# A change to a kernel

A Trainium2 kernel in raw Bass. Each change is traced through the code before it is run; then its result is given, and at the end why.

## The inputs

From the reference program:

~~~python
D_MODEL = 1024
BATCH = 1
SEQ = 256
DEPTH = 2
GRID_W = 64
HEAD_DIM = 64
NORM_EPS = 1e-6
RW_HEADS = 8
RW_DIM = RW_HEADS * HEAD_DIM
DECAY_RANK = 64
ICLR_RANK = 64
GATE_RANK = 128
RWKV_GN_EPS = 64e-5
RW_IN = 3 * RW_DIM + DECAY_RANK + ICLR_RANK + GATE_RANK
ATT_HEADS = 8
ATT_KV_HEADS = 2
ATT_DIM = ATT_HEADS * HEAD_DIM
ATT_KV_DIM = ATT_KV_HEADS * HEAD_DIM
ATT_IN = ATT_DIM + 2 * ATT_KV_DIM
Q_BLOCK = 128
ROPE_THETA = 10000.0
E_IN = RW_IN + ATT_IN
GLA_HEADS = 4
GLA_DK = D_MODEL // 2
GLA_DV = D_MODEL
GLA_DKH = GLA_DK // GLA_HEADS
GLA_DVH = GLA_DV // GLA_HEADS
GLA_GATE_RANK = 16
GLA_GATE_NORM = 16.0
GLA_CHUNK = 64
O_IN = 2 * GLA_DK + GLA_DV + GLA_GATE_RANK + GLA_DV
D_FF = 2816
N_EXPERTS = 8
TOP_K = 2
D_FF_EXPERT = 3584
MOE_BLOCK = 128
N_EVEN = (DEPTH + 1) // 2
N_ODD = DEPTH // 2
kernel_name = 'hybrid_rwkv7_gqa_gla_moe_encoder'
~~~

The reference program's inputs, by name, type and shape:

~~~text
x: float32 [1, 256, 1024]
e_norm1: float32 [1, 1024]
e_w_in: float32 [1, 1024, 2560]
e_shift_mu: float32 [1, 1792]
e_w0_f: float32 [1, 512]
e_w_up_f: float32 [1, 64, 512]
e_w0_b: float32 [1, 512]
e_w_up_b: float32 [1, 64, 512]
e_a0_f: float32 [1, 512]
e_a_up_f: float32 [1, 64, 512]
e_a0_b: float32 [1, 512]
e_a_up_b: float32 [1, 64, 512]
e_g_up: float32 [1, 128, 512]
e_k_k: float32 [1, 512]
e_k_a: float32 [1, 512]
e_r_k: float32 [1, 512]
e_gn_w: float32 [1, 512]
e_gn_b: float32 [1, 512]
e_q_norm: float32 [1, 64]
e_k_norm: float32 [1, 64]
e_w_out: float32 [1, 1024, 1024]
e_norm2: float32 [1, 1024]
e_ffn_gate: float32 [1, 1024, 2816]
e_ffn_up: float32 [1, 1024, 2816]
e_ffn_down: float32 [1, 2816, 1024]
o_norm1: float32 [1, 1024]
o_w_in: float32 [1, 1024, 3088]
o_gate_up_f: float32 [1, 16, 512]
o_gate_bias_f: float32 [1, 512]
o_gate_up_b: float32 [1, 16, 512]
o_gate_bias_b: float32 [1, 512]
o_out_norm: float32 [1, 256]
o_w_out: float32 [1, 1024, 1024]
o_norm2: float32 [1, 1024]
o_router: float32 [1, 1024, 8]
o_exp_gate: float32 [1, 8, 1024, 3584]
o_exp_up: float32 [1, 8, 1024, 3584]
o_exp_down: float32 [1, 8, 3584, 1024]
~~~

## The kernel

This version passes the check below. Parts that the changes do not touch are left out, as marked.

~~~python
import concourse.bass as bass
from concourse import mybir
from contextlib import ExitStack
import numpy as np
D, S = 1024, 256
P = 128
KT = D // P
TT = S // P
HD = 64
RW = 512
RT = RW // P
C = 64
# ... lines 13 to 17 left out
E = 8
FE = 3584
FET = FE // P
CAP = 96
# ... lines 22 to 25 left out
GROUP = 3
# ... lines 27 to 64 left out
W_LO = W_HI + 2 * GROUP * D
N_SCRATCH = W_LO + 2 * GROUP * D
TOP = 229344
# ... lines 68 to 71 left out
def program(nc, io):
# ... lines 73 to 76 left out
    mul, add, sub = ALU.mult, ALU.add, ALU.subtract
# ... lines 78 to 80 left out
    def sem(name):
        return ctx.enter_context(nc.semaphore(name))
    with ctx:
        ring = sb("ring", [P, RING, GROUP * D])
        xT = sb("xT", [P, KT, S])
# ... lines 86 to 91 left out
        ps = [ctx.enter_context(nc.psum_tensor(f"bank{i}", [P, 512], f32)) for i in range(8)]
# ... lines 93 to 101 left out
        def area(at, *shape):
            n = int(np.prod(shape))
            v = scratch[:, at:at + n]
            if len(shape) == 1:
                return v
            names = "abcde"[:len(shape)]
            return v.rearrange(f"p ({' '.join(names)}) -> p {' '.join(names)}", **dict(zip(names, shape)))
        def two(b, n=2):
            return ps[b][:, :].rearrange("p (a b) -> p a b", a=n)
        def parts(name, at, shape):
            return tuple(nc.alloc_sbuf_tensor_at(f"{name}_{part}", [P] + shape, f32r, offset=TOP - 4 * (N_SCRATCH - a))
                         for part, a in zip(("high", "low"), at))
        x_split = parts("x", (X_HI, X_LO), [KT, S])
        w_split = parts("w", (W_HI, W_LO), [2, GROUP * D])
        def high_part(dst, src):
            return nc.scalar.activation(dst, src, ACT.Copy)
        def low_part(dst, src, high):
            return nc.vector.tensor_tensor(dst, src, high.bitcast(f32), sub)
# ... lines 120 to 123 left out
        ident = cst("ident")
        consts_loaded, rest_loaded, x_loaded = sem("consts_loaded"), sem("rest_loaded"), sem("x_loaded")
        slot_loaded = [sem(f"slot_loaded{i}") for i in range(RING)]
        back_loaded = [sem(f"back_loaded{i}") for i in range(RING)]
        front_high, back_high, front_split, back_split = (sem(n) for n in ("front_high", "back_high", "front_split", "back_split"))
        tile_done = sem("tile_done")
        x_high_ready, x_split_ready = sem("x_high_ready"), sem("x_split_ready")
        dve_order, act_order = sem("dve_order"), sem("act_order")
        squares_ready, sum_ready, rstd_ready, xn_ready = (sem(n) for n in ("squares_ready", "sum_ready", "rstd_ready", "xn_ready"))
# ... lines 133 to 141 left out
        def load_group(sp, g, src):
# ... lines 143 to 146 left out
            else:
                sp.dma_start(ring[:, g % RING, 0:2 * D], src[:, 0:2 * D]).then_inc(slot_loaded[g % RING], 16)
                sp.dma_start(ring[:, g % RING, 2 * D:], src[:, 2 * D:]).then_inc(back_loaded[g % RING], 16)
# ... lines 150 to 161 left out
        def split_high(act, g, free=None):
# ... lines 163 to 165 left out
            for n in range(GROUP):
                high_part(piece(w_split[0], g % 2, n), piece(ring, g % RING, n)).then_inc(back_high if n == 2 else front_high, 1)
# ... lines 168 to 178 left out
        def x_high(act, src, pairs=range(4), ready=None):
            for j in pairs:
                if ready:
                    ready(j)
                high_part(x_split[0][:, 2 * j:2 * j + 2], src[:, 2 * j:2 * j + 2]).then_inc(x_high_ready, 1)
        def x_low(dve, m, src, pairs=range(4), before=0):
            for i, j in enumerate(pairs):
                dve.wait_ge(x_high_ready, 4 * m + before + i + 1)
                two_tiles = slice(2 * j, 2 * j + 2)
                low_part(x_split[1][:, two_tiles], src[:, two_tiles], x_split[0][:, two_tiles]).then_inc(x_split_ready, 1)
# ... lines 189 to 204 left out
        def norm_scale(dve, n, gain):
            dve.wait_ge(rstd_ready, n + 1)
            for k in range(KT):
                nc.vector.scalar_tensor_tensor(xn[:, k], xT[:, k], par(gain, k), rstd[:, :], mul, mul).then_inc(xn_ready, 1)
        def norm_scale_split(dve, n, gain, m):
            dve.wait_ge(rstd_ready, n + 1)
            for j in range(4):
                for k in (2 * j, 2 * j + 1):
                    nc.vector.scalar_tensor_tensor(xn[:, k], xT[:, k], par(gain, k), rstd[:, :], mul, mul).then_inc(xn_ready, 1)
# ... lines 214 to 228 left out
        x_transposed, xT_ready, proj_copied = (sem(n) for n in ("x_transposed", "xT_ready", "proj_copied"))
        with nc.Block(no_gpsimd_drain=True) as block:
            @block.sync
            def _(sp):
                for t in range(TT):
                    sp.dma_start(x_tok[:, t], io["x"][t * P:(t + 1) * P, :]).then_inc(x_loaded, 16)
                first = CONST["cos"][0]
                sp.dma_start(const[:, 0:first], io["const"][:, 0:first]).then_inc(consts_loaded, 16)
                sp.dma_start(param[:, :], io["param"]).then_inc(consts_loaded, 16)
                for g in range(RING):
                    load_group(sp, g, stream[g])
                    if g == 1:
                        sp.dma_start(const[:, first:], io["const"][:, first:]).then_inc(rest_loaded, 16)
                        sp.dma_start(small[:, :], io["small"]).then_inc(rest_loaded, 16)
                load_ahead(sp, G_IN0, G_IN0 + N_IN0 - 1)
            @block.tensor
            def _(pe):
# ... lines 246 to 275 left out
            def _(act):
                act.wait_ge(consts_loaded, 32)
                split_high(act, 0)
                norm_rstd(act, 0)
                x_high(act, xn, ready=xn_pair(act, 0))
                split_high(act, 1)
                for j in range(10):
                    g = (2 * j + 1) // GROUP + 2
                    if g < N_IN0 and g > (2 * j - 1) // GROUP + 2:
                        split_high(act, g, GROUP * (g - 1))
                    act.wait_ge(tile_done, 2 * j + 2)
                    if j < 7:
                        dst = proj[:, 2 * j:2 * j + 2, 1:S + 1]
                    elif j < 9:
                        dst = qk[:, 2 * (j - 7):2 * (j - 7) + 2]
                    else:
                        nc.scalar.activation(qk[:, 4], ps[j % 4][:, 0:S], ACT.Copy)
                        nc.scalar.activation(v_tok.rearrange("p t n -> p (t n)"), ps[j % 4][:, S:2 * S], ACT.Copy)
                        break
                    nc.scalar.activation(dst, two(j % 4), ACT.Copy).then_inc(proj_copied, 1)
            @block.vector
            def _(dve):
                dve.wait_ge(consts_loaded, 32)
                for j in range(4):
                    dve.wait_ge(x_transposed, j + 1)
                    nc.vector.tensor_copy(xT[:, 2 * j:2 * j + 2], two(j)).then_inc(xT_ready, 1)
                dve.wait_ge(xT_ready, 4)
                norm_squares(dve, 0, squares0)
                split_low(dve, 0)
                norm_scale_split(dve, 0, "e_norm1", 0)
                split_low(dve, 1)
                dve_then(dve, nc.vector.memset(proj[:, :, 0:1], 0.0))
                dve_then(dve, nc.vector.memset(proj[:, :, S + 1:S + 2], 0.0))
                for j in range(7):
                    g = (2 * j + 1) // GROUP + 2
                    if g < N_IN0 and g > (2 * j - 1) // GROUP + 2:
                        split_low(dve, g)
                    dve.wait_ge(proj_copied, j + 1)
                    pair = proj[:, 2 * j:2 * j + 2]
                    dve_then(dve, nc.vector.tensor_tensor(shift_sum, pair[:, :, 0:S], pair[:, :, 2:S + 2], add))
                    dve_then(dve, nc.vector.scalar_tensor_tensor(shift_sum, shift_sum, 0.5, pair[:, :, 1:S + 1], mul, sub))
                    for i in range(2):
                        dve_then(dve, nc.vector.scalar_tensor_tensor(shifted[2 * j + i], shift_sum[:, i], par("mu", 2 * j + i),
                                                                     pair[:, i, 1:S + 1], mul, add))
# ... lines 320 to 323 left out
        (qk_sq_ready, qk_sum_ready, qk_rstd_ready, qk_normed, rotated, rope_ready, scores_ready, max_ready, exp_ready,
         probs_ready, probs_turned, turned_copied, heads_ready, heads_copied) = (
            sem(n) for n in ("qk_sq_ready", "qk_sum_ready", "qk_rstd_ready", "qk_normed", "rotated", "rope_ready", "scores_ready",
# ... lines 327 to 347 left out
        (low_ready, ranks_ready, sig_ready, kk_sq_ready, kk_sum_ready, kk_floor_ready, kk_scale_ready, gate_done, gate_copied,
         run_ready, scales_ready, bonus_in, bonus_sum) = (
            sem(n) for n in ("low_ready", "ranks_ready", "sig_ready", "kk_sq_ready", "kk_sum_ready", "kk_floor_ready",
                             "kk_scale_ready", "gate_done", "gate_copied", "run_ready", "scales_ready", "bonus_in", "bonus_sum"))
        kk_sq, kk_scale = run[:, 0], run[:, 1]
        with nc.Block(no_gpsimd_drain=True) as block:
            @block.vector
            def _(dve):
# ... lines 356 to 372 left out
                nc.vector.tensor_tensor(rope_flat, rope_flat, sq_qk, add).then_inc(rope_ready, 1)
# ... lines 374 to 443 left out
            def _(act):
# ... lines 445 to 462 left out
                for n in range(2):
                    nc.scalar.activation(halves(gate, n), two(6 + n), ACT.Copy).then_inc(gate_copied, 1)
# ... lines 465 to 472 left out
                def copy_turned(u):
# ... lines 474 to 476 left out
                    nc.scalar.activation(probs_t[:, u % 2], two(4 + u % 2), ACT.Copy).then_inc(turned_copied, 1)
                def copy_heads(i):
                    act.wait_ge(heads_ready, 2 * i + 2)
                    nc.scalar.activation(yT[:, 4 + i], ps[6 + i % 2][:, 0:S], ACT.Copy).then_inc(heads_copied, 1)
# ... lines 481 to 501 left out
            def _(pe):
# ... lines 503 to 584 left out
        (grams_ready, grams_taken_dve, grams_taken_act, w_ready, w_copied, u_ready, u_copied, y_ready, y_taken, s_ready,
         state_ready) = (sem(n) for n in names)
        inverse_ready = [sem(f"inverse_ready{q}") for q in range(2)]
        product_ready = [sem(f"product_ready{q}") for q in range(2)]
        product_masked = [sem(f"product_masked{q}") for q in range(2)]
        blocks_ready = [sem(f"blocks_ready{q}") for q in range(2)]
# ... lines 591 to 607 left out
        with nc.Block(no_gpsimd_drain=True) as block:
            @block.tensor
            def _(pe):
# ... lines 611 to 709 left out
            def _(act):
                for s in range(0, NCH, 2):
                    for q in range(2):
                        o = slots[q]
                        for n, (name, bank) in enumerate((("MT", 1), ("Bt", 5), ("Kt", 6), ("Vt", 7))):
                            if name == "Vt" and s + q >= 2:
                                continue
                            act.wait_ge(grams_ready, gram_groups(s + q) + bank + 1)
                            if name == "MT":
                                act.wait_ge(grams_ready, gram_groups(s + q) + 3)
                                for d in range(2):
                                    last = nc.scalar.activation(o[name][:, RT * d:RT * (d + 1)], side_by_side(1 + d)[:, :, 0], ACT.Copy)
                            else:
                                last = nc.scalar.activation(o[name], bank8(bank), ACT.Copy)
                            last.then_inc(grams_taken_act, 1)
                    for r in (s, s + 1):
                        act.wait_ge(w_ready, r + 1)
                        nc.scalar.activation(W, bank8(4), ACT.Copy).then_inc(w_copied, 1)
                        act.wait_ge(u_ready, r + 1)
                        nc.scalar.activation(U, bank8(5), ACT.Copy).then_inc(u_copied, 1)
            @block.vector
            def _(dve):
# ... lines 732 to 742 left out
                for s in range(0, NCH, 2):
                    for q in range(2):
# ... lines 745 to 755 left out
                        nc.vector.tensor_tensor(o["XT"], o["XT"], eye, add).then_inc(inverse_ready[q], 1)
# ... lines 757 to 767 left out
                            nc.vector.tensor_tensor(dirs(slots[q]["P"]), dirs(bank8(4 * q)), both(f"level{LEVELS[n]}"), mul)\
# ... lines 769 to 787 left out
        (mean_ready, centred, var_ready, y_rstd_ready, gated) = (
            sem(n) for n in ("mean_ready", "centred", "var_ready", "y_rstd_ready", "gated"))
        with nc.Block(no_gpsimd_drain=True) as block:
            @block.tensor
            def _(pe):
                for n in range(2):
                    nc.tensor.matmul(ps[n][:, :], cst("headsum"), halves(yA, n), start=True, stop=True).then_inc(mean_ready, 1)
                for n in range(2):
                    pe.wait_ge(centred, n + 1)
                    nc.tensor.matmul(ps[2 + n][:, :], cst("headsum"), halves(y_sq, n), start=True, stop=True).then_inc(var_ready, 1)
            @block.scalar
            def _(act):
                split_high(act, G_OUT0)
                x_high(act, yT, (2, 3))
                for n in range(2):
                    act.wait_ge(var_ready, n + 1)
                    act_then(act, nc.scalar.activation(halves(y_rstd, n), two(2 + n), ACT.Ln, scale=1.0 / HD, bias=par("gn_eps")))
                for n in range(2):
                    nc.scalar.activation(halves(y_rstd, n), halves(y_rstd, n), ACT.Exp, scale=-0.5).then_inc(y_rstd_ready, 1)
                x_high(act, yT, (0, 1), lambda j: act.wait_ge(gated, j + 1))
            @block.vector
            def _(dve):
                for n in range(2):
                    dve.wait_ge(mean_ready, n + 1)
                    dve_then(dve, nc.vector.scalar_tensor_tensor(halves(yA, n), two(n), -1.0 / HD, halves(yA, n), mul, add))
                    nc.vector.tensor_tensor(halves(y_sq, n), halves(yA, n), halves(yA, n), mul).then_inc(centred, 1)
                split_low(dve, G_OUT0)
                x_low(dve, 1, yT, (2, 3))
                for n in range(2):
                    dve.wait_ge(y_rstd_ready, n + 1)
                    y = halves(yA, n)
                    dve_then(dve, nc.vector.tensor_tensor(y, y, halves(y_rstd, n), mul))
                    for i in (2 * n, 2 * n + 1):
                        dve_then(dve, nc.vector.tensor_scalar(yA[:, i], yA[:, i], par("gn_w", i), par("gn_b", i), mul, add))
                    dve_then(dve, nc.vector.tensor_tensor(y, y, halves(bonus, n), add))
                    nc.vector.tensor_tensor(y, y, halves(gate, n), mul).then_inc(gated, 1)
                for n in range(2):
                    x_low(dve, 1, yT, (n,), 2 + n)
        out_added = sem("out_added")
# ... lines 827 to 837 left out
        def add_out(dve, use, first_tile, squares):
            for n in range(4):
                dve.wait_ge(tile_done, first_tile + 2 * n + 2)
                x = xT[:, 2 * n:2 * n + 2]
                nc.vector.tensor_tensor(x, x, two(n), add).then_inc(out_added, 1)
                dve.wait_ge(out_added, 8 * use + n + 1)
# ... lines 844 to 848 left out
        (acc_zero, pair_done, silu_ready, product_done, hidden_high, hidden_ready, down_done) = (
            sem(n) for n in ("acc_zero", "pair_done", "silu_ready", "product_done", "hidden_high", "hidden_ready", "down_done"))
        with nc.Block(no_gpsimd_drain=True) as block:
            @block.sync
            def _(sp):
                load_ahead(sp, G_IN0 + N_IN0 - 1, G_FFN + FT)
            @block.tensor
            def _(pe):
# ... lines 857 to 886 left out
            def _(act):
                split_high(act, G_OUT0 + 1)
                split_high(act, G_OUT0 + 2, T_OUT0 + 3)
                def pair_high(j, i=0):
                    g = G_FFN + j
                    act.wait_ge(slot_loaded[g % RING], i * 16 + 16 * (g // RING + 1))
                    for n in range(2):
                        high_part(piece(w_split[0], g % 2, n), piece(ring, g % RING, n)).then_inc(front_high, 1)
                def down_high(j):
                    g = G_FFN + j
                    high_part(piece(w_split[0], g % 2, 2), piece(ring, g % RING, 2)).then_inc(back_high, 1)
                def hidden(t, j):
# ... lines 899 to 901 left out
                    high_part(hidden_split[0][:, j % 2], hidden_f[:, j % 2]).then_inc(hidden_high, 1)
# ... lines 903 to 922 left out
            def _(dve):
# ... lines 924 to 932 left out
                def down_low(t, j):
                    g = G_FFN + j
                    dve.wait_ge(back_high, t + (G_FFN + 1))
                    low_part(piece(w_split[1], g % 2, 2), piece(ring, g % RING, 2), piece(w_split[0], g % 2, 2)).then_inc(back_split, 1)
                def hidden(t, j):
# ... lines 938 to 940 left out
                    low_part(hidden_split[1][:, j % 2], hidden_f[:, j % 2], hidden_split[0][:, j % 2]).then_inc(hidden_ready, 1)
# ... lines 942 to 945 left out
                dve.wait_ge(out_added, 4)
# ... lines 947 to 958 left out
                for n in range(4):
                    x = xT[:, 2 * n:2 * n + 2]
                    nc.vector.tensor_tensor(x, x, two(n), add).then_inc(out_added, 1)
# ... lines 962 to 969 left out
        (gates_loaded, low1_ready, proj1_copied, low1_copied, z_ready, z_copied) = (
            sem(n) for n in ("gates_loaded", "low1_ready", "proj1_copied", "low1_copied", "z_ready", "z_copied"))
# ... lines 972 to 974 left out
        abs_ready, log_ready, run1_ready, scales1_ready, qk1_ready = (
            sem(n) for n in ("abs_ready", "log_ready", "run1_ready", "scales1_ready", "qk1_ready"))
# ... lines 977 to 980 left out
        with nc.Block(no_gpsimd_drain=True) as block:
            @block.sync
            def _(sp):
                sp.dma_start(gate_up, io["gate_up"]).then_inc(gates_loaded, 16)
                load_ahead(sp, G_FFN + FT, G_OUT1)
            @block.tensor
            def _(pe):
# ... lines 988 to 1028 left out
            def _(act):
# ... lines 1030 to 1034 left out
                nc.scalar.activation(low1[0:GRANK, :], ps[4][0:GRANK, 0:S], ACT.Copy).then_inc(low1_copied, 1)
# ... lines 1036 to 1071 left out
            def _(dve):
                dve.wait_ge(out_added, 8)
# ... lines 1074 to 1114 left out
        (outputs_zero, k1_turned, k1_copied, att_ready, att_taken, att_masked, add1_ready, states_ready, o_ready, o_sq_ready, o_rstd_ready,
         o_scaled, o_turned, mixed1) = (
            sem(n) for n in ("outputs_zero", "k1_turned", "k1_copied", "att_ready", "att_taken", "att_masked", "add1_ready", "states_ready", "o_ready",
                             "o_sq_ready", "o_rstd_ready", "o_scaled", "o_turned", "mixed1"))
        with nc.Block(no_gpsimd_drain=True) as block:
            @block.vector
            def _(dve):
# ... lines 1122 to 1137 left out
                for s in range(3):
                    for n in range(4):
# ... lines 1140 to 1143 left out
                        if s == 0:
                            nc.vector.tensor_tensor(new, two(4 + n), scale, mul).then_inc(states_ready, 1)
# ... lines 1146 to 1164 left out
            def _(act):
                for n in range(4):
                    act.wait_ge(k1_turned, n + 1)
                    nc.scalar.activation(K_tok[:, n // 2, n % 2], ps[2 + n][:, :].rearrange("p (h n) -> p h n", h=GH), ACT.Copy)\
                        .then_inc(k1_copied, 1)
                for t in range(TT):
                    for h in range(GH):
                        act.wait_ge(o_ready, 2 * t + h // 2 + 1)
                        nc.scalar.activation(o_tok[:, t, h], ps[2 * t + h // 2][:, (h % 2) * S:(h % 2 + 1) * S], ACT.Square,
                                             accum_out=o_stats[:, 0, t, h:h + 1]).then_inc(o_sq_ready, 1)
                for t in range(TT):
                    act.wait_ge(o_sq_ready, GH * TT)
                    act_then(act, nc.scalar.activation(o_stats[:, 1, t], o_stats[:, 0, t], ACT.Ln, scale=1.0 / (2 * P), bias=par("eps")))
                for t in range(TT):
                    nc.scalar.activation(o_stats[:, 1, t], o_stats[:, 1, t], ACT.Exp, scale=-0.5).then_inc(o_rstd_ready, 1)
                split_high(act, G_OUT1)
                x_high(act, yT, ready=lambda j: act.wait_ge(mixed1, j + 1))
            @block.tensor
            def _(pe):
                pe.wait_ge(qk1_ready, 2)
                for t in range(TT):
                    for d in range(2):
                        for h in range(GH):
                            for b in range(2):
                                c = slice((2 * t + b) * C, (2 * t + b + 1) * C)
                                last = nc.tensor.matmul(bank8(t)[C * b:C * (b + 1), GH * d + h], K1[:, d, h, c], Q1[:, d, h, c], start=True, stop=True)
                    last.then_inc(att_ready, 1)
                for n in range(4):
                    for h in range(GH):
                        last = nc.tensor.transpose(ps[2 + n][:, h * P:(h + 1) * P], K1[:, n % 2, h, (n // 2) * P:(n // 2 + 1) * P], ident)
# ... lines 1195 to 1213 left out
                for s in range(3):
                    for n in range(4):
                        d = n // 2
                        c = s if d == 0 else NCH - 1 - s
                        rows = slice(C * (c % 2), C * (c % 2 + 1))
# ... lines 1219 to 1229 left out
                for t in range(TT):
                    for j in range(GH):
                        pe.wait_ge(o_scaled, GH * t + j + 1)
                        for v in range(2):
                            last = nc.tensor.transpose(ps[4 + j][:, v * S + t * P:v * S + (t + 1) * P], o_tok[:, t, j, v * P:(v + 1) * P], ident)
                        if t:
                            last.then_inc(o_turned, 1)
        w_moe = io["w_moe"].rearrange("e t p n -> (e t) p n")
        N_MOE = E * FET
        def load_front(sp, tile, g, split):
            sp.wait_ge(front_split, split)
            sp.dma_start(ring[:, g % RING, 0:2 * D], w_moe[bass.ds(tile, 1), :, 0:2 * D].rearrange("a p n -> (a p) n"))\
                .then_inc(slot_loaded[g % RING], 16)
        def load_back(sp, tile, g, split):
            sp.wait_ge(back_split, split)
            sp.dma_start(ring[:, g % RING, 2 * D:], w_moe[bass.ds(tile, 1), :, 2 * D:].rearrange("a p n -> (a p) n"))\
                .then_inc(back_loaded[g % RING], 16)
        def front_high_part(act, g, n, turns):
            if n == 0:
                act.wait_ge(slot_loaded[g % RING], (turns + (g // RING + 1)) * 16)
            high_part(piece(w_split[0], g % 2, n), piece(ring, g % RING, n)).then_inc(front_high, 1)
        def back_high_part(act, g, turns):
            act.wait_ge(back_loaded[g % RING], (turns + ((g - G_MOE) // RING + 1)) * 16)
            high_part(piece(w_split[0], g % 2, 2), piece(ring, g % RING, 2)).then_inc(back_high, 1)
        def front_low_part(dve, g, n, tiles):
            dve.wait_ge(front_high, tiles * 2 + (2 * g + n + 1))
            last = low_part(piece(w_split[1], g % 2, n), piece(ring, g % RING, n), piece(w_split[0], g % 2, n))
            if n:
                last.then_inc(front_split, 1)
        def back_low_part(dve, g, tiles):
            dve.wait_ge(back_high, tiles + (g + 1))
            low_part(piece(w_split[1], g % 2, 2), piece(ring, g % RING, 2), piece(w_split[0], g % 2, 2)).then_inc(back_split, 1)
        squares3 = area(0, KT, S)
        x_tok1 = area(0, TT, D)
        logits, top_idx_f = area(11264, TT, E), area(11280, TT, E)
        top = area(11296, TT, E)
        top_idx = sb("top_idx", [P, TT, E], u32)
        gap = area(11312, 4, TT)
        chosen, weight, hot = area(11328, TT, E), area(11344, TT, E), area(11360, 2, TT, E)
# ... lines 1269 to 1276 stand in the diff
                load_ahead(sp, G_OUT1, G_MOE)
                load_front(sp, RING, G_MOE + RING, G_MOE + 1)
                load_front(sp, RING + 1, G_MOE + RING + 1, G_MOE + 2)
                load_back(sp, RING, G_MOE + RING, G_MOE + 1)
            @block.tensor
# ... lines 1282 to 1287 stand in the diff
                        last = nc.tensor.matmul(ps[4][:, t * E:(t + 1) * E], xn[:, k, t * P:(t + 1) * P], sml("router")[:, k * E:(k + 1) * E],
# ... lines 1289 to 1294 stand in the diff
                pe.wait_ge(chosen_ready, 1)
                nc.tensor.matmul(ps[5][:, 0:E], cst("before"), chosen[:, 0], start=True, stop=True)
                nc.tensor.matmul(ps[5][:, E:2 * E], cst("ones"), chosen[:, 0], start=True, stop=False)
                nc.tensor.matmul(ps[5][:, E:2 * E], cst("before"), chosen[:, 1], start=False, stop=True)
                nc.tensor.matmul(ps[5][:, 2 * E:3 * E], cst("ones"), chosen[:, 0], start=True, stop=False)
                nc.tensor.matmul(ps[5][:, 2 * E:3 * E], cst("ones"), chosen[:, 1], start=False, stop=True).then_inc(ranks1_ready, 1)
            @block.scalar
            def _(act):
                split_high(act, G_OUT1 + 1)
                split_high(act, G_OUT1 + 2, T_OUT1 + 3)
                act.wait_ge(tile_done, T_OUT1 + 2 * GROUP)
                for n in range(2):
# ... lines 1307 to 1312 stand in the diff
                nc.scalar.activation(gap[:, 1], gap[:, 0], ACT.Exp).then_inc(gap_exp, 1)
                for n in range(4):
                    act.wait_ge(turned1, n + 1)
                    nc.scalar.activation(x_tok1[:, n // 2, (n % 2) * 512:(n % 2 + 1) * 512], ps[n][:, :], ACT.Copy).then_inc(tok1_copied, 1)
            @block.vector
            def _(dve):
# ... lines 1319 to 1327 left out
                dve.wait_ge(logits_ready, 1)
                dve_then(dve, nc.vector.tensor_copy(logits.rearrange("p t e -> p (t e)"), ps[4][:, 0:TT * E]))
# ... lines 1330 to 1333 left out
                nc.vector.tensor_tensor(gap[:, 0], top[:, :, 1], top[:, :, 0], sub).then_inc(gap_ready, 1)
# ... lines 1335 to 1337 left out
                nc.vector.tensor_tensor(chosen, hot[:, 0], hot[:, 1], add).then_inc(chosen_ready, 1)
                dve.wait_ge(gap_exp, 1)
                dve_then(dve, nc.vector.tensor_scalar(gap[:, 2], gap[:, 1], 1.0, None, add))
                dve_then(dve, nc.vector.reciprocal(gap[:, 2], gap[:, 2]))
                dve_then(dve, nc.vector.tensor_tensor(gap[:, 3], gap[:, 1], gap[:, 2], mul))
                for t in range(TT):
                    dve_then(dve, nc.vector.tensor_scalar(weight[:, t], hot[:, 0, t], gap[:, 2, t:t + 1], None, mul))
                    dve_then(dve, nc.vector.scalar_tensor_tensor(weight[:, t], hot[:, 1, t], gap[:, 3, t:t + 1], weight[:, t], mul, add))
                dve.wait_ge(ranks1_ready, 1)
                dve_then(dve, nc.vector.tensor_copy(rank.rearrange("p t e -> p (t e)"), ps[5][:, 0:2 * E]))
                dve_then(dve, nc.vector.tensor_copy(counts, ps[5][:, 2 * E:3 * E]))
                dve_then(dve, nc.vector.tensor_reduce(most, counts, AX, ALU.max))
                for p in range(PASSES):
# ... lines 1351 to 1369 stand in the diff
            def __init__(self, p):
                self.p, self.tiles0, self.e0 = p, N_MOE * p, E * p
                self.g0 = G_MOE + self.tiles0
        def all_passes(eng, body):
            body(eng, Pass(0))
# ... lines 1375 to 1377 left out
        def moe_loads(sp, at):
# ... lines 1379 to 1387 left out
                for j in range(RING):
                    turn(i, j)
            for j in range(RING - 1):
                turn(N_MOE // RING - 1, j)
# ... lines 1392 to 1405 stand in the diff
                    for t in range(TT):
                        last = nc.tensor.matmul(ps[2 + n][:, (k % 4) * CAP:(k % 4 + 1) * CAP], x_tok1[:, t, k * P:(k + 1) * P],
                                                place_flat[:, bass.ds(e + t * E, 1)].rearrange("p a n -> p (a n)"),
                                                start=(t == 0), stop=(t == TT - 1))
                last.then_inc(gathered, 1)
            def pair_rows(t, rows):
                g = g0 + t
                w = tile_pair(g)
                for k in rows:
                    last = split_product(ps[4 + t % 2][0:CAP, 0:2 * P],  (slots_split[0][:, k], slots_split[1][:, k]),
# ... lines 1416 to 1418 left out
            def pair(e, at_tile, t, turned=True):
# ... lines 1420 to 1423 left out
                pair_rows(t, range(3, KT)).then_inc(pair_e_done, 1)
            def turn(e, at_tile, t):
                pe.wait_ge(hidden_e_ready, e * FET + at_tile + (tiles0 + t + 1))
                nc.tensor.transpose(ps[6 + t % 2][:, 0:CAP], hidden_e[0:CAP, t % 2], ident[0:CAP, 0:CAP]).then_inc(turned_e, 1)
            def down(e, at_tile, t, first=False):
                w = [piece(v, (g0 + t) % 2, 2) for v in w_split]
                pe.wait_ge(back_split, e * FET + at_tile + (g0 + t + 1))
                pe.wait_ge(turned_ready, e * FET + at_tile + (tiles0 + t + 1))
                for n in range(2):
                    last = split_product(ps[n][0:CAP, :], (turned_split[0][:, t % 2], turned_split[1][:, t % 2]),
                                   (w[0][:, n * 512:(n + 1) * 512], w[1][:, n * 512:(n + 1) * 512]), first, False, skip_group_check=True)
                last.then_inc(down_e_done, 1)
            def scatter(e, pieces):
# ... lines 1437 to 1445 stand in the diff
                    for t in range(1, RING + 1):
                        pair(e, i * RING, t + 1)
                        down(e, i * RING, t)
                for t in range(FET - RING + 1, FET - 1):
                    pair(e, 0, t + 1)
                    down(e, 0, t)
                if not last:
                    pe.wait_ge(back_copied, 4 * (p + 1))
                    gather(e + 1, 0)
                turn(e, 0, FET - 1)
                if not last:
                    gather(e + 1, 1)
                down(e, 0, FET - 1)
# ... lines 1459 to 1465 stand in the diff
                scatter(e, (2, 3))
                if not last:
                    down(e + 1, 0, 0, first=True)
            pe.wait_ge(placed, TT * (p + 1))
            if p:
                pe.wait_ge(x_added, 4 * e0)
            for n in range(2):
                gather(0, n)
# ... lines 1474 to 1483 stand in the diff
            expert(E - 1, True)
        def moe_activations(act, at):
            p, tiles0, e0, g0 = at.p, at.tiles0, at.e0, at.g0
            def gathered_high(e):
                for n in range(2):
                    act.wait_ge(gathered, e * 2 + (2 * e0 + n + 1))
                    high_part(slots_split[0][:, 4 * n:4 * n + 4], ps[2 + n][:, 0:4 * CAP].rearrange("p (a b) -> p a b", a=4))\
                        .then_inc(slots_high, 1)
            def step(e, i, t, front=True, back=True, gather=False):
                done = e * FET + i * RING + (tiles0 + t + 1)
                act.wait_ge(pair_e_done, done)
                nc.scalar.activation(silu_e[0:CAP, t % 2], ps[4 + t % 2][0:CAP, 0:P], ACT.Silu).then_inc(silu_e_ready, 1)
# ... lines 1496 to 1498 left out
                act.wait_ge(turned_e, done)
                high_part(turned_split[0][:, t % 2], ps[6 + t % 2][:, 0:CAP]).then_inc(turned_high, 1)
# ... lines 1501 to 1504 left out
                if back:
                    act.wait_ge(down_e_done, done)
                    back_high_part(act, g0 + t + 1, turns)
            def expert(e, last):
                with act.Fori(0, TURNS) as i:
                    for t in range(1, RING + 1):
                        step(e, i, t)
                for t in range(1, RING):
# ... lines 1513 to 1519 stand in the diff
                act.wait_ge(down_e_done, tiles0 + 1)
                for n in range(2):
                    front_high_part(act, g0, n, 0)
                back_high_part(act, g0, 0)
                for n in range(2):
                    front_high_part(act, g0 + 1, n, 0)
            def back_copy(n):
                act.wait_ge(back_turned, 4 * p + n + 1)
                nc.scalar.activation(back[0:CAP, 2 * n:2 * n + 2], ps[2 + n % 2][0:CAP, :].rearrange("p (a b) -> p a b", a=2), ACT.Copy)\
                    .then_inc(back_copied, 1)
# ... lines 1530 to 1535 left out
            with act.Fori(0, E - 1) as e:
                expert(e, False)
            expert(E - 1, True)
        def moe_elementwise(dve, at):
            p, tiles0, e0, g0 = at.p, at.tiles0, at.e0, at.g0
            dve_then(dve, nc.vector.tensor_scalar(rank_p, rank, float(CAP * p), None, sub))
            for t in range(TT):
                slots_b = cst("slots").unsqueeze(1).to_broadcast([P, E, CAP])
# ... lines 1544 to 1553 stand in the diff
                for n in range(2):
                    dve.wait_ge(slots_high, e * 2 + (2 * e0 + n + 1))
                    low_part(slots_split[1][:, 4 * n:4 * n + 4], ps[2 + n][:, 0:4 * CAP].rearrange("p (a b) -> p a b", a=4),
                             slots_split[0][:, 4 * n:4 * n + 4]).then_inc(slots_ready, 1)
# ... lines 1558 to 1565 stand in the diff
                nc.vector.tensor_tensor(hidden_e[0:CAP, t % 2], silu_e[0:CAP, t % 2], ps[4 + t % 2][0:CAP, P:2 * P], mul)\
                    .then_inc(hidden_e_ready, 1)
                if front:
                    front_low_part(dve, g0 + t + 2, 0, e * FET + at_tile)
                if added is not None:
                    add_scattered(added, (0, 1))
                dve.wait_ge(turned_high, count)
                low_part(turned_split[1][:, t % 2], ps[6 + t % 2][:, 0:CAP], turned_split[0][:, t % 2]).then_inc(turned_ready, 1)
# ... lines 1574 to 1577 left out
                if back:
                    back_low_part(dve, g0 + t + 1, e * FET + at_tile)
            def expert(e, last):
                with dve.Fori(0, TURNS) as i:
                    for t in range(1, RING + 1):
                        step(e, i * RING, t)
                for t in range(1, RING):
# ... lines 1585 to 1591 stand in the diff
                    step(e + 1, 0, 0, added=e)
                add_scattered(e, (2, 3))
            if p:
                for n in range(2):
                    front_low_part(dve, g0, n, 0)
# ... lines 1597 to 1601 left out
            with dve.Fori(0, E - 1) as e:
                expert(e, False)
            expert(E - 1, True)
        with nc.Block(no_gpsimd_drain=True) as block:
            @block.sync
            def _(sp):
                all_passes(sp, moe_loads)
            @block.tensor
            def _(pe):
                all_passes(pe, moe_products)
            @block.scalar
            def _(act):
                all_passes(act, moe_activations)
# ... lines 1615 to 1639 stand in the diff
    def put(name, v):
        a, b = CONST[name]
        out[:, a:b] = v
    p = np.arange(P)
    put("ident", np.eye(P))
# ... lines 1645 to 1669 left out
    put("slots", np.arange(CAP)[None])
    put("experts", np.arange(E)[None])
# ... lines 1672 to 1676 left out
def _groups(tiles):
# ... lines 1678 to 1680 left out
    return np.ascontiguousarray(out.reshape(n, GROUP, P, D).transpose(0, 2, 1, 3)).reshape(n, P, GROUP * D)
def _hidden_groups(gate, up, down):
    n = gate.shape[1] // P
    pairs = np.stack([_tiles(gate).reshape(n, P, KT, P), _tiles(up).reshape(n, P, KT, P)], 3)
    return np.concatenate([pairs.reshape(n, P, 2 * D), down.reshape(n, P, D)], 2)
def _arrays(i):
# ... lines 1687 to 1711 left out
    puts("router", i["o_router"][0].reshape(KT, P, E).transpose(1, 0, 2).reshape(P, KT * E))
# ... lines 1713 to 1715 left out
    q = w0[:, RW_IN:RW_IN + ATT].reshape(D, 2, 4, HD).transpose(0, 2, 1, 3).reshape(D, ATT)
# ... lines 1717 to 1729 left out
def kernel(**inputs):
# ... lines 1731 to 1734 left out
    io = {n: nc.dram_tensor(f"in_{n}", a.shape, mybir.dt.float32, kind="ExternalInput").ap() for n, a in arrays.items()}
    io["out"] = nc.dram_tensor("out_y", (S, D), mybir.dt.float32, kind="ExternalOutput").ap()
# ... lines 1737 to 1739 left out
~~~

## The check

Each version is built for the chip and then run in the instruction-level simulator with its race detector on. The run must end, and the outputs must be finite and agree with the reference within bounds. A version can fail by a data race, a semaphore race, a deadlock, NaN or inf, wrong values, a read of memory that it has not written, or a refusal by the build. The simulator fills memory that was never written with NaN and refuses most reads of bytes that still belong to an earlier tile.

## Change 1, to the kernel above

~~~diff
--- before.py
+++ after.py
@@ -1269,8 +1269,10 @@
         rank, counts = area(11392, TT, E), area(11408, E)
         most = area(11416, 1)
         more = sb("more", [P, PASSES], i32)
-        (logits_ready, turned1, tok1_copied, gap_ready, gap_exp, chosen_ready, ranks1_ready, routed) = (
-            sem(n) for n in ("logits_ready", "turned1", "tok1_copied", "gap_ready", "gap_exp", "chosen_ready", "ranks1_ready", "routed"))
+        x_res = area(13504, TT, D)
+        (logits_ready, turned1, tok1_copied, gap_ready, gap_exp, chosen_ready, ranks1_ready, routed, res_turned, res_copied) = (
+            sem(n) for n in ("logits_ready", "turned1", "tok1_copied", "gap_ready", "gap_exp", "chosen_ready", "ranks1_ready", "routed",
+                             "res_turned", "res_copied"))
         with nc.Block(no_gpsimd_drain=True) as block:
             @block.sync
             def _(sp):
@@ -1282,6 +1284,11 @@
             def _(pe):
                 project_out(pe, G_OUT1, T_OUT1, 4)
                 norm_sum(pe, 3, squares3)
+                for n in range(4):
+                    pe.wait_ge(out_added, 8 + 2 * (n // 2) + 2)
+                    for k in range(4 * (n // 2), 4 * (n // 2) + 4):
+                        last = nc.tensor.transpose(ps[n][:, (k % 4) * P:(k % 4 + 1) * P], xT[:, k, (n % 2) * P:(n % 2 + 1) * P], ident)
+                    last.then_inc(res_turned, 1)
                 for t in range(TT):
                     for k in range(KT):
                         pe.wait_ge(xn_ready, 3 * KT + k + 1)
@@ -1289,6 +1296,7 @@
                                                 start=(k == 0), stop=(k == KT - 1))
                 last.then_inc(logits_ready, 1)
                 for n in range(4):
+                    pe.wait_ge(res_copied, n + 1)
                     for k in range(4 * (n % 2), 4 * (n % 2) + 4):
                         last = nc.tensor.transpose(ps[n][:, (k % 4) * P:(k % 4 + 1) * P], xn[:, k, (n // 2) * P:(n // 2 + 1) * P], ident)
                     last.then_inc(turned1, 1)
@@ -1307,6 +1315,9 @@
                     front_high_part(act, G_MOE, n, 0)
                 back_high_part(act, G_MOE, 0)
                 norm_rstd(act, 3)
+                for n in range(4):
+                    act.wait_ge(res_turned, n + 1)
+                    nc.scalar.activation(x_res[:, n % 2, (n // 2) * 512:(n // 2 + 1) * 512], ps[n][:, :], ACT.Copy).then_inc(res_copied, 1)
                 for n in range(2):
                     front_high_part(act, G_MOE + 1, n, 0)
                 act.wait_ge(gap_ready, 1)
@@ -1351,19 +1362,18 @@
                     last = nc.vector.tensor_scalar(more[:, p:p + 1], most, float(CAP * p), None, ALU.is_gt)
                 last.then_inc(routed, 1)
         place = area(2048, TT, E, CAP)
-        placed_weight = area(3584, TT, E, CAP)
-        back = area(5120, E, S)
+        back = nc.alloc_sbuf_tensor_at("back", [P, E, S], f32r, offset=TOP - 4 * (N_SCRATCH - 5120))
         silu_e, hidden_e = area(7168, 2, P), area(7168 + 2 * P, 2, P)
-        y_slot = area(7680, D)
+        y_split = parts("y", (11456, 11456 + D), [D])
         slots_split = parts("slots", (9216, 9216 + KT * CAP), [KT, CAP])
         turned_split = parts("turned", (9216 + 2 * KT * CAP, 9216 + (2 * KT + 2) * CAP), [2, CAP])
-        place_flat, back_flat = area(2048, TT * E, CAP), area(5120, E * S)
-        rank_p = area(11424, TT, E)
-        (placed, weights_placed, back_turned, back_copied, gathered, slots_high, slots_ready, pair_e_done, silu_e_ready, hidden_e_ready, turned_e,
-         turned_high, turned_ready, down_e_done, y_copied, scattered, x_added) = (
-            sem(n) for n in ("placed", "weights_placed", "back_turned", "back_copied", "gathered", "slots_high", "slots_ready", "pair_e_done",
-                             "silu_e_ready", "hidden_e_ready", "turned_e", "turned_high", "turned_ready", "down_e_done", "y_copied",
-                             "scattered", "x_added"))
+        place_flat, back_flat = area(2048, TT * E, CAP), back.rearrange("p e s -> p (e s)")
+        rank_p, weight_flat = area(11424, TT, E), area(11344, TT * E)
+        (placed, back_turned, back_copied, gathered, slots_high, slots_ready, pair_e_done, silu_e_ready, hidden_e_ready, turned_e,
+         turned_high, turned_ready, down_e_done, y_high, y_split_ready, scattered, x_added) = (
+            sem(n) for n in ("placed", "back_turned", "back_copied", "gathered", "slots_high", "slots_ready", "pair_e_done",
+                             "silu_e_ready", "hidden_e_ready", "turned_e", "turned_high", "turned_ready", "down_e_done", "y_high",
+                             "y_split_ready", "scattered", "x_added"))
         TURNS = FET // RING - 1
         SCATTER_BANK = [2, 3, 7, 2]
         class Pass:
@@ -1392,14 +1402,13 @@
             load_back(sp, N_MOE - 1, at.g0 + RING - 1, at.g0 + N_MOE - RING)
         def moe_products(pe, at):
             p, tiles0, e0, g0 = at.p, at.tiles0, at.e0, at.g0
-            def turn_weights(n):
-                pe.wait_ge(weights_placed, TT * (p + 1))
+            def turn_places(n):
                 if n >= 2:
                     pe.wait_ge(back_copied, 4 * p + n - 1)
                 for e in (2 * n, 2 * n + 1):
                     for t in range(TT):
                         last = nc.tensor.transpose(ps[2 + n % 2][0:CAP, (e % 2) * S + t * P:(e % 2) * S + (t + 1) * P],
-                                                   placed_weight[:, t, e], ident)
+                                                   place[:, t, e], ident)
                 last.then_inc(back_turned, 1)
             def gather(e, n):
                 for k in range(4 * n, 4 * n + 4):
@@ -1437,9 +1446,11 @@
                 for r in pieces:
                     if r == 3:
                         pe.wait_ge(x_added, e * 4 + (4 * e0 + 1))
-                    for k in (2 * r, 2 * r + 1):
-                        last = nc.tensor.matmul(ps[SCATTER_BANK[r]][:, (k % 2) * S:(k % 2 + 1) * S], y_slot[0:CAP, k * P:(k + 1) * P],
-                                                back_flat[0:CAP, bass.ds(e * S, S)], start=True, stop=True)
+                    half, t = r // 2, r % 2
+                    pe.wait_ge(y_split_ready, e * 2 + (2 * e0 + half + 1))
+                    for n in range(2):
+                        last = nc.tensor.matmul(ps[SCATTER_BANK[r]][:, :], back_flat[0:CAP, bass.ds(e * S + t * P, P)],
+                                                y_split[n][0:CAP, half * 512:(half + 1) * 512], start=(n == 0), stop=(n == 1))
                     last.then_inc(scattered, 1)
             def expert(e, last):
                 with pe.Fori(0, TURNS) as i:
@@ -1459,7 +1470,6 @@
                 if not last:
                     pe.wait_ge(slots_ready, e * 2 + (2 * e0 + 4))
                     pair(e + 1, 0, 0, turned=False)
-                pe.wait_ge(y_copied, e * 2 + (2 * e0 + 2))
                 scatter(e, (0, 1))
                 if not last:
                     pair(e + 1, 0, 1)
@@ -1474,10 +1484,10 @@
             pe.wait_ge(slots_ready, 2 * e0 + 2)
             pair(0, 0, 0, turned=False)
             for n in range(2):
-                turn_weights(n)
+                turn_places(n)
             pair(0, 0, 1)
             for n in range(2, 4):
-                turn_weights(n)
+                turn_places(n)
             down(0, 0, 0, first=True)
             with pe.Fori(0, E - 1) as e:
                 expert(e, False)
@@ -1513,7 +1523,8 @@
                     end = t == RING - 1
                     step(e, TURNS, t, front=not (last and t >= RING - 2), back=not (last and end), gather=end and not last)
                 act.wait_ge(down_e_done, e * FET + (tiles0 + FET + 1))
-                nc.scalar.activation(y_slot[0:CAP, 512:1024], ps[1][0:CAP, :], ACT.Copy).then_inc(y_copied, 1)
+                for n in range(2):
+                    high_part(y_split[0][0:CAP, n * 512:(n + 1) * 512], ps[n][0:CAP, :]).then_inc(y_high, 1)
                 if not last:
                     step(e + 1, 0, 0)
             if p:
@@ -1544,10 +1555,6 @@
                 dve_then(dve, nc.vector.tensor_tensor(place[:, t], slots_b, rank_p[:, t].unsqueeze(2).to_broadcast([P, E, CAP]), ALU.is_equal))
                 nc.vector.tensor_tensor(place[:, t], place[:, t], chosen[:, t].unsqueeze(2).to_broadcast([P, E, CAP]), mul)\
                     .then_inc(placed, 1)
-            dve.wait_ge(placed, TT * (p + 1))
-            for t in range(TT):
-                nc.vector.tensor_tensor(placed_weight[:, t], place[:, t], weight[:, t].unsqueeze(2).to_broadcast([P, E, CAP]), mul)\
-                    .then_inc(weights_placed, 1)
             if p == 0:
                 nc.vector.memset(area(11440, 1), 0.0).then_inc(down_e_done, 1)
             def gathered_low(e):
@@ -1558,8 +1565,10 @@
             def add_scattered(e, pieces):
                 for r in pieces:
                     dve.wait_ge(scattered, e * 4 + (4 * e0 + r + 1))
-                    x = xT[:, 2 * r:2 * r + 2]
-                    nc.vector.tensor_tensor(x, x, two(SCATTER_BANK[r]), add).then_inc(x_added, 1)
+                    half, t = r // 2, r % 2
+                    x = x_res[:, t, half * 512:(half + 1) * 512]
+                    nc.vector.scalar_tensor_tensor(x, ps[SCATTER_BANK[r]][:, :], weight_flat[:, bass.ds(e + t * E, 1)], x, mul, add)\
+                        .then_inc(x_added, 1)
             def step(e, at_tile, t, front=True, back=True, gather=False, added=None):
                 count = e * FET + at_tile + (tiles0 + t + 1)
                 dve.wait_ge(silu_e_ready, count)
@@ -1585,7 +1594,10 @@
                     end = t == RING - 1
                     step(e, TURNS * RING, t, front=not (last and t >= RING - 2), back=not (last and end), gather=end and not last)
                 dve.wait_ge(down_e_done, e * FET + (tiles0 + FET + 1))
-                nc.vector.tensor_copy(y_slot[0:CAP, 0:512], ps[0][0:CAP, :]).then_inc(y_copied, 1)
+                for n in range(2):
+                    dve.wait_ge(y_high, e * 2 + (2 * e0 + n + 1))
+                    half = slice(n * 512, (n + 1) * 512)
+                    low_part(y_split[1][0:CAP, half], ps[n][0:CAP, :], y_split[0][0:CAP, half]).then_inc(y_split_ready, 1)
                 if last:
                     add_scattered(e, (0, 1))
                 else:
@@ -1615,25 +1627,12 @@
             @block.vector
             def _(dve):
                 all_passes(dve, moe_elementwise)
-        y_tok = area(0, TT, D)
-        (result_turned, result_copied, stored) = (sem(n) for n in ("result_turned", "result_copied", "stored"))
+        stored = sem("stored")
         with nc.Block(no_gpsimd_drain=True) as block:
-            @block.tensor
-            def _(pe):
-                for n in range(4):
-                    for k in range(4 * (n % 2), 4 * (n % 2) + 4):
-                        last = nc.tensor.transpose(ps[n][:, (k % 4) * P:(k % 4 + 1) * P], xT[:, k, (n // 2) * P:(n // 2 + 1) * P], ident)
-                    last.then_inc(result_turned, 1)
-            @block.vector
-            def _(dve):
-                for n in range(4):
-                    dve.wait_ge(result_turned, n + 1)
-                    nc.vector.tensor_copy(y_tok[:, n // 2, (n % 2) * 512:(n % 2 + 1) * 512], ps[n][:, :]).then_inc(result_copied, 1)
             @block.sync
             def _(sp):
                 for t in range(TT):
-                    sp.wait_ge(result_copied, 2 * (t + 1))
-                    sp.dma_start(io["out"][t * P:(t + 1) * P, :], y_tok[:, t]).then_inc(stored, 16)
+                    sp.dma_start(io["out"][t * P:(t + 1) * P, :], x_res[:, t]).then_inc(stored, 16)
                 sp.wait_ge(stored, 32)
 def _const():
     out = np.zeros((P, N_CONST), np.float32)
~~~

### Trace

1. Hunks in order.
   - Router setup: adds `x_res = area(13504, TT, D)` (words 13504 to 15552) and the semaphores `res_turned`, `res_copied`.
   - Router PE: adds four groups of transposes of `xT` into banks 0 to 3, and a `res_copied` wait before each `turned1` group.
   - Router ACT: adds four copies from banks 0 to 3 into `x_res`.
   - MoE setup: `placed_weight` and `y_slot` go. `back` becomes an f32r tensor at 5120, `y_split` takes 11456 to 13504, and `weight_flat` names 11344.
   - MoE PE: `turn_places` transposes `place`, and `scatter` has two matmuls into a whole bank. The wait on `y_copied` becomes a wait on `y_split_ready`.
   - MoE ACT: two high parts of y. MoE DVE: two low parts, the weight product removed, and the weighted add into `x_res`.
   - Final block: only the DMAs of `x_res` remain.

2. Router PE, bank reuse. Banks 0 to 3 hold `project_out` results until `add_out` reads `two(n)`. Are they free in time? The wait is `out_added, 8 + 2 * (n // 2) + 2`. For n=0 and 1 it is 10; earlier uses end at 8, so pairs 0 and 1 (k 0 to 3) are added and banks 0 and 1 are read. For n=2 and 3 it is 12: all pairs are added and banks 2 and 3 are read. The transposes for n=0,1 read k 0..3, and for n=2,3 k 4..7, which are exactly the added tiles. Both the data and the banks are covered.

3. Where does `norm_sum(pe, 3, ...)` put its sum? If it is in banks 0 to 3, the new transposes, which do not wait for `rstd_ready`, would overwrite it. The body is left out. The printed lines put x in banks 0 to 3 before norm 0 and logits in bank 4, and do not name the sum's bank. This remains an unseen line.

4. Indices: `x_res[:, n % 2, (n // 2) * 512:...]` gets bank n, whose columns are `k % 4` and whose rows are token tile `n % 2`. n=1: tile 1, features 0..511. n=2: tile 0, features 512..1023. Consistent. The old group `turned1` overwrites bank n after `pe.wait_ge(res_copied, n + 1)`, so ACT's read is done. Its copy to `x_tok1` still has n//2, n%2 on both sides.

5. Does the router block cycle? ACT waits for `res_turned`, which needs `norm_sum` and the DVE adds. Neither needs `res_copied`. The ACT copies stand after `norm_rstd(act, 3)`, so xn can proceed, logits follow, and PE then finds `res_copied` met. No cycle in the printed lines.

6. Space and aliasing. `rank_p` is 11424..11440, the memset word is 11440, and y parts are 11456..12480 and 12480..13504; `x_res` follows at 13504..15552. Slots parts end at 9216+1536=10752, turned parts at 10752+384=11136, under the logits at 11264. `back` 5120..7168 ends where `silu_e` starts. Does `x_res` meet `xn`, `x_split` or `w_split`? Those offsets are left out. An overlap with `x_split` would be harmless: the transposes come after all `project_out` matmuls, and the Trainium skill's tensor engine page says matmuls complete in program order. An overlap with xn or w_split would not be, and cannot be judged here.

7. `turn_places` lost its own wait. `pe.wait_ge(placed, TT * (p + 1))` stands before `gather(0, n)` on the same queue, so both halves of `place` are written. In pass 1, DVE rewrites `place` after its last adds of pass 0, which need `scattered` from PE, after all gathers. Ordered. The removed DVE wait served `placed_weight` alone; between the two writes of `place[:, t]` a `dve_then` remains.

8. `back`: ACT writes [0:96, 2n:2n+2] of an f32r handle with a Copy, the same form as `high_part`. Values are 0 or 1, so rounding loses nothing. `back.rearrange(...)` is called on the handle from `alloc_sbuf_tensor_at`, whereas PSUM handles are indexed first, `ps[b][:, :].rearrange`. Whether the handle offers it is not settled by the printed code. Pass 1 `back_copy` waits for `back_turned`, which follows pass 0's scatters on PE.

9. y values. At expert e=0, ACT waits down_e_done 29 (28 downs plus the memset's one), writes high 0 and 1, y_high 1, 2. DVE waits 29, then y_high 1, reads bank 0; ACT is by then on bank 1. DVE reads bank 1 after y_high 2. No bank is shared in time. At e=3: waits 113 and y_high 7, 8. At e=7: 225, y_high 15, 16. Pass 1 adds 2*e0=16. Counts agree.

10. Overwrites of banks 0 and 1: `down(e + 1, 0, 0, first=True)` follows `scatter(e, (2, 3))`, which waits y_split_ready 2e+2. That implies both low parts, hence both high parts. Closed. Overwrites of `y_split`: the next expert's high parts need downs that PE issues after the scatter matmuls, which complete first.

11. Scatter banks [2, 3, 7, 2]. For a non-last e, gathers for e+1 filled banks 2 and 3; `slots_ready` at e*2 + 4 says DVE has read them. For e=7, bank 2 last held r=3 of e=6; y_split_ready 15 comes from DVE after `add_scattered(6, (2, 3))` in its queue. r=3 waits x_added 4e+1, the read of r=0. Bank 7 was last read for tile 27, before `down(e, 0, FET - 1)` via `turned_ready`. The next transpose to bank 7 waits for the hidden of tile 1, after the adds of r=2 and 3.

12. Shapes: stationary back [96,128], moving y [96,512], output [128,512], one whole bank, both f32r. start at n=0 clears the full bank, n=1 accumulates. High plus low against 0/1 rebuilds y. r gives half = r//2, t = r%2 in both `scatter` and `add_scattered`.

13. Weighted add: in0 is PSUM, in1 is SBUF `x_res`, one PSUM tensor, as the Trainium skill's PSUM page allows. The scalar is `weight_flat[:, bass.ds(e + t * E, 1)]`, row t*8+e of `weight[TT,E]`, written in the router block under `dve_then`. A token absent from the pass gets a zero row, so no double counting arises. A register-held offset on a pointer scalar is new; no printed line shows one, and the Trainium skill does not say it is refused. The weight moves outside the linear sum, so the result is equal.

14. Waits for cycles: PE at scatter needs y_split_ready; DVE needs y_high; ACT needs the down that PE has issued. ACT's `step(e + 1, 0, 0)` stands after the high parts. No cycle. The final DMAs read `x_res` after the block's end, where the old PE read DVE's `xT` under the same boundary; each column of `x_res` was written by ACT in the router block, and `stored` reaches 32.

15. Weighing: no fault follows from printed lines. Residual risks are the dynamic pointer scalar, the handle's `rearrange`, and the unseen placement of the sum bank and of 13504..15552. The riskiest access is the reuse of banks 0 and 1 by the next expert's `down`, closed by `pe.wait_ge(y_split_ready, e * 2 + (2 * e0 + half + 1))` at half 1. The forecast is a pass, with a build refusal next most likely.

Verdict before the run: it passes the check (chance of passing: 77 in 100).

### Result

The version was refused by the build.

~~~text
AssertionError: a register-held lhsT / LDWEIGHTS address is not supported with float32r operands
  line 1384, in all_passes: body(eng, Pass(0))
  line 1493, in moe_products: expert(e, False)
  line 1473, in expert: scatter(e, (0, 1))
  line 1452, in scatter: last = nc.tensor.matmul(ps[SCATTER_BANK[r]][:, :], back_flat[0:CAP, bass.ds(e * S + t * P, P)],
~~~

## Trying a fix

The message refuses a float32r matmul whose stationary address sits in a register. Line 1452, reached through `expert(e, False)` and `scatter(e, (0, 1))`, passes `back_flat[0:CAP, bass.ds(e * S + t * P, P)]` as lhsT. There `e` is the `pe.Fori` counter, and the change made `back` f32r and moved it from moving to stationary operand. The repair can supply a fixed float32r address holding the current expert's 256 columns. Words 3584 to 5120, freed by `placed_weight`, have room. ACT can copy the slice there just before the high parts of y: `y_high` and `y_split_ready` then carry the copy to PE, while `down_e_done` keeps it behind the previous scatter. `back` can return to float32, since only ACT reads it. No other printed matmul has a register-held lhsT.

~~~diff
--- before.py
+++ after.py
@@ -1363,10 +1363,11 @@
                 last.then_inc(routed, 1)
         place = area(2048, TT, E, CAP)
-        back = nc.alloc_sbuf_tensor_at("back", [P, E, S], f32r, offset=TOP - 4 * (N_SCRATCH - 5120))
+        back = area(5120, E, S)
+        back_now = nc.alloc_sbuf_tensor_at("back_now", [P, S], f32r, offset=TOP - 4 * (N_SCRATCH - 3584))
         silu_e, hidden_e = area(7168, 2, P), area(7168 + 2 * P, 2, P)
         y_split = parts("y", (11456, 11456 + D), [D])
         slots_split = parts("slots", (9216, 9216 + KT * CAP), [KT, CAP])
         turned_split = parts("turned", (9216 + 2 * KT * CAP, 9216 + (2 * KT + 2) * CAP), [2, CAP])
-        place_flat, back_flat = area(2048, TT * E, CAP), back.rearrange("p e s -> p (e s)")
+        place_flat, back_flat = area(2048, TT * E, CAP), area(5120, E * S)
         rank_p, weight_flat = area(11424, TT, E), area(11344, TT * E)
         (placed, back_turned, back_copied, gathered, slots_high, slots_ready, pair_e_done, silu_e_ready, hidden_e_ready, turned_e,
@@ -1450,5 +1451,5 @@
                     pe.wait_ge(y_split_ready, e * 2 + (2 * e0 + half + 1))
                     for n in range(2):
-                        last = nc.tensor.matmul(ps[SCATTER_BANK[r]][:, :], back_flat[0:CAP, bass.ds(e * S + t * P, P)],
+                        last = nc.tensor.matmul(ps[SCATTER_BANK[r]][:, :], back_now[0:CAP, t * P:(t + 1) * P],
                                                 y_split[n][0:CAP, half * 512:(half + 1) * 512], start=(n == 0), stop=(n == 1))
                     last.then_inc(scattered, 1)
@@ -1524,4 +1525,5 @@
                     step(e, TURNS, t, front=not (last and t >= RING - 2), back=not (last and end), gather=end and not last)
                 act.wait_ge(down_e_done, e * FET + (tiles0 + FET + 1))
+                high_part(back_now[0:CAP, :], back_flat[0:CAP, bass.ds(e * S, S)])
                 for n in range(2):
                     high_part(y_split[0][0:CAP, n * 512:(n + 1) * 512], ps[n][0:CAP, :]).then_inc(y_high, 1)
~~~

PE's lhsT is now fixed, so the refusal cannot recur there. The 256 words end at 3840, below `back` at 5120, and no semaphore count changes. ACT's read of `back` follows `back_copied` through PE's wait before `down(e, 0, FET - 1)`. The new risk is a register-held ACT input. The register-held pointer scalar in `add_scattered` had not been reached by the build, and remains the larger risk, beside the unseen placement of `x_res`. Chance of passing: 70 in 100.

The patched version passed the check.

The run confirms that the fixed address of `back_now` lifts the refusal and that the register-held ACT input and pointer scalar build. It does not test the hunks one by one, and the patched version was not run on a chip. The patch cures the fault. It gives up `back` as float32r and adds one ACT copy per expert; the high and low parts of y and the weighted add stay.

## Why change 1 failed

The rule comes from the builder's message: with float32r operands, a matmul's stationary address must be fixed when the program is built. Before the change the register-held slice of `back_flat` was the moving operand, and lhsT was `y_slot[0:CAP, k * P:(k + 1) * P]`, with a Python `k`. That operand order kept `scatter` clear of the rule; the change reversed it and made both operands float32r.

On a chip. The build refuses this version, so no program exists and nothing reaches a chip.

The trace in hindsight. Step 12 stopped short. It set down "stationary back [96,128], moving y [96,512]" with "both f32r" and checked shapes and start flags, but not how the stationary address is formed. The diff shows the role change: `bass.ds` stands in the second input on the removed line and in the first on the added one. The printed `gather` keeps `bass.ds` in the moving operand too, a sign that the new form was untried.

Step 13 put the question of a register-held offset to the DVE scalar alone, and that form built in the patched version. Step 8 looked at the ACT writes of `back` and at its `rearrange`, not at its use as lhsT; the build went past the `rearrange` line. Step 15 therefore named two build risks and omitted the real one, and its forecast of a pass was wrong. The scalar, the sum bank and the place of `x_res`, which the trace also doubted, are unchanged in the patched version, which passed.

To carry over. When a change swaps the stationary and moving operands of a matmul inside a register loop, or turns one of them into float32r, check whether the new lhsT has a fixed address; here the builder refuses a register-held one with float32r operands.
